# Transformer trunk with gated linear attention and differential attention branches

A Trainium2 kernel in Tile, and a series of changes to it. Each change is traced through the code, then its result is given.

Each layer runs over units of 512 rows. `prep_gen` normalises, transposes and modulates the input into `hhi` and `hlo`, `dense_gen` issues the seven input projections and the output projection, `gla_gen` runs the gated linear scan, and `qk_gen` and `attn_gen` serve four differential attention heads. `run_streams` interleaves these generators by a model clock and by `need` and `done` events, taking the first ready one in its list, and this fixes the order of the code. Matmuls go to PSUM banks under the tags `acc`, `sc`, `tp` and `po`; the scalar and vector engines evacuate them, and the projections and scores are kept precise by splitting operands into a high and a low part. Semaphores are generated, and each tag's slots pass from tile to tile in the order of first writes.

## The inputs

The reference program's inputs, by name, type and shape:

~~~text
x: float32 [1, 2048, 1024]
c: float32 [1, 1024]
w_ada: float32 [2, 1024, 3072]
b_ada: float32 [2, 3072]
norm_g: float32 [2, 1024]
w_in: float32 [2, 1024, 3600]
conv_w: float32 [2, 4, 1024]
w_gk: float32 [2, 16, 256]
b_gk: float32 [2, 256]
gla_norm_g: float32 [2, 128]
qn_g: float32 [2, 64]
kn_g: float32 [2, 64]
lam_q1: float32 [2, 64]
lam_k1: float32 [2, 64]
lam_q2: float32 [2, 64]
lam_k2: float32 [2, 64]
diff_norm_g: float32 [2, 128]
w_out: float32 [2, 1024, 1024]
~~~

## The kernel

This version passes the check below.

~~~python
import math
from contextlib import ExitStack
import concourse.bass as bass
import concourse.tile as tile
from concourse import mybir
from concourse.masks import make_identity
from concourse._compat import with_exitstack
F32 = mybir.dt.float32
F32R = mybir.dt.float32r
BF16 = mybir.dt.bfloat16
AF = mybir.ActivationFunctionType
ALU = mybir.AluOpType
AX = mybir.AxisListType
PSUM = bass.MemoryType.PSUM
DRAM = bass.MemoryType.DRAM
P = 128
D = 1024
KT = D // P
UT = 512
TT = UT // P
CH = 64
EPS = 1e-6
NEG = -1e30
C_GQ, C_GV, C_GLR, C_GZ, C_D = 0, 512, 1024, 1040, 1552
@with_exitstack
def trunk_kernel(ctx, tc, x, c, w_ada, b_ada, norm_g, w_in, conv_w, w_gk, b_gk, gla_norm_g,
                 qn_g, kn_g, lam_q1, lam_k1, lam_q2, lam_k2, diff_norm_g, w_out, out):
    nc = tc.nc
    L = w_in.shape[0]
    S = x.shape[1]
    NU = S // UT
    xin, outf = x[0], out[0]
    pool = lambda name, bufs, **kw: ctx.enter_context(tc.tile_pool(name=name, bufs=bufs, **kw))
    cst = pool("cst", 1)
    p_h = pool("p_h", 1)
    p_x = pool("p_x", 1)
    p_t = pool("p_t", 4)
    p_raw = pool("p_raw", 4)
    p_w = pool("p_w", 3)
    p_oT = pool("p_oT", 8)
    p_s = pool("p_s", 4)
    p_at = pool("p_at", 2)
    p_kv = pool("p_kv", 5)
    p_q = pool("p_q", 6)
    p_o = pool("p_o", 1)
    p_z = pool("p_z", 2)
    p_sm = pool("p_sm", 4)
    ps_a = pool("ps_a", 4, space=PSUM)
    ps_s = pool("ps_s", 2, space=PSUM)
    ps_t = pool("ps_t", 1, space=PSUM)
    ps_o = pool("ps_o", 1, space=PSUM)
    dram = pool("dram", 1, space=DRAM)
    V, A, G, T = nc.vector, nc.scalar, nc.gpsimd, nc.tensor
    def acc():
        return ps_a.tile([P, 512], F32, tag="acc", name="acc")
    def sc():
        return ps_s.tile([P, 512], F32, tag="sc", name="sc")
    def tp():
        return ps_t.tile([P, 512], F32, tag="tp", name="tp")
    def po():
        return ps_o.tile([P, 512], F32, tag="po", name="po")
    def t2(shape=(P, 512), dt=F32):
        return p_t.tile(list(shape), dt, tag="t2", name="t2")
    ident = cst.tile([P, P], F32, name="ident")
    make_identity(nc, ident)
    ones = cst.tile([P, P], F32, name="ones")
    V.memset(ones, 1.0)
    mhalf = cst.tile([P, 16], F32, name="mhalf")
    V.memset(mhalf, -0.5)
    tri = cst.tile([P, P], F32, name="tri")
    G.memset(tri, 1.0 / 16.0)
    G.affine_select(out=tri, in_=tri, pattern=[[-1, P]], compare_op=ALU.is_gt, fill=0.0, base=0,
                    channel_multiplier=1)
    V.memset(tri[CH:P, 0:CH], 0.0)
    chk = cst.tile([P, 2], F32, name="chk")
    V.memset(chk, 0.0)
    V.memset(chk[0:CH, 0:1], 1.0 / 16.0)
    V.memset(chk[CH:P, 1:2], 1.0 / 16.0)
    mrow = cst.tile([1, P], BF16, name="mrow")
    V.memset(mrow, 0.0)
    V.memset(mrow[:, 0:CH], 1.0)
    mcol = cst.tile([1, CH], BF16, name="mcol")
    V.memset(mcol, NEG)
    R_C, R_N, R_B, R_CW = 0, 8, 8 + 8 * L, 8 + 24 * L
    R_GG, R_Q, R_K, R_DG = 8 + 56 * L, 8 + 57 * L, 8 + 58 * L, 8 + 59 * L
    NR = 8 + 60 * L
    rows = p_s.tile([P, P], F32, tag="s", name="rows")
    if NR < P:
        V.memset(rows, 0.0)
    nc.sync.dma_start(rows[R_C:R_C + 8, :], c.rearrange("o (k p) -> (o k) p", p=P))
    nc.sync.dma_start(rows[R_N:R_N + 8 * L, :], norm_g.rearrange("l (k p) -> (l k) p", p=P))
    for l in range(L):
        nc.sync.dma_start(rows[R_B + 16 * l:R_B + 16 * l + 16, :],
                          b_ada[l, 0:2 * D].rearrange("(k p) -> k p", p=P))
    nc.sync.dma_start(rows[R_CW:R_CW + 32 * L, :], conv_w.rearrange("l j (k p) -> (l j k) p", p=P))
    nc.sync.dma_start(rows[R_GG:R_GG + L, :], gla_norm_g)
    for half in range(2):
        nc.sync.dma_start(rows[R_Q:R_Q + L, half * 64:half * 64 + 64], qn_g)
        nc.sync.dma_start(rows[R_K:R_K + L, half * 64:half * 64 + 64], kn_g)
    nc.sync.dma_start(rows[R_DG:R_DG + L, :], diff_norm_g)
    vec = cst.tile([P, P], F32, name="vec")
    vps = tp()
    T.transpose(vps[:, 0:P], rows, ident)
    V.tensor_copy(vec, vps[:, 0:P])
    cact = cst.tile([P, KT], F32, name="cact")
    A.activation(cact, vec[:, R_C:R_C + KT], AF.Tanh, scale=0.5)
    V.scalar_tensor_tensor(cact, cact, 1.0, vec[:, R_C:R_C + KT], op0=ALU.add, op1=ALU.mult)
    V.tensor_scalar(cact, cact, 0.5, None, op0=ALU.mult)
    class Layer:
        pass
    layers = []
    for l in range(L):
        y = Layer()
        y.lam_init = 0.8 - 0.6 * math.exp(-0.3 * l)
        y.G = cst.tile([P, 1], F32, name=f"G{l}")
        V.scalar_tensor_tensor(y.G, vec[:, R_Q + l:R_Q + l + 1], 0.125, vec[:, R_K + l:R_K + l + 1],
                               op0=ALU.mult, op1=ALU.mult)
        y.gg = cst.tile([P, 1], F32, name=f"gg{l}")
        V.tensor_scalar(y.gg, vec[:, R_GG + l:R_GG + l + 1], 0.5, None, op0=ALU.mult)
        y.dg = cst.tile([P, 1], F32, name=f"dg{l}")
        V.tensor_scalar(y.dg, vec[:, R_DG + l:R_DG + l + 1], 0.5 * (1.0 - y.lam_init), None, op0=ALU.mult)
        y.cw = lambda j, ct, l=l: vec[:, R_CW + 32 * l + 8 * j + ct:R_CW + 32 * l + 8 * j + ct + 1]
        lm = t2((P, 4, 64))
        for i, v_ in enumerate((lam_q1, lam_k1, lam_q2, lam_k2)):
            nc.sync.dma_start(lm[:, i, :], v_[l:l + 1, :].broadcast_to([P, 64]))
        V.tensor_tensor(lm[:, 0, :], lm[:, 0, :], lm[:, 1, :], op=ALU.mult)
        V.tensor_tensor(lm[:, 1, :], lm[:, 2, :], lm[:, 3, :], op=ALU.mult)
        l2 = p_sm.tile([P, 2], F32, tag="l2", name="l2", bufs=1)
        V.tensor_reduce(l2, lm[:, 0:2, :], axis=AX.X, op=ALU.add)
        A.activation(l2, l2, AF.Exp)
        y.nlam = cst.tile([P, 1], F32, name=f"nlam{l}")
        V.tensor_tensor(y.nlam, l2[:, 1:2], l2[:, 0:1], op=ALU.subtract)
        V.tensor_scalar(y.nlam, y.nlam, y.lam_init, None, op0=ALU.subtract)
        layers.append(y)
    def gate_weights(l):
        y = layers[l]
        y.wgk = cst.tile([33, 256], F32, tag="wgk", name=f"wgk{l}")
        nc.sync.dma_start(y.wgk[0:16, :], w_gk[l])
        nc.sync.dma_start(y.wgk[16:32, :], w_gk[l])
        nc.sync.dma_start(y.wgk[32:33, :], b_gk[l:l + 1, :])
        y.wglr = cst.tile([P, KT, 32], F32R, tag="wglr", name=f"wglr{l}")
        gr = t2((P, KT, 16))
        nc.sync.dma_start(gr, w_in[l, :, C_GLR:C_GLR + 16].rearrange("(k p) n -> p k n", p=P))
        V.tensor_copy(y.wglr[:, :, 0:16], gr)
        V.tensor_tensor(y.wglr[:, :, 16:32], gr, y.wglr[:, :, 0:16].bitcast(F32), op=ALU.subtract)
    def ada_part(l, part, wait):
        y = layers[l]
        if part < 2:
            ps = None
        else:
            y.gate = cst.tile([P, D], F32, tag="gate", name=f"gate{l}")
            nc.sync.dma_start(y.gate, b_ada[l:l + 1, 2 * D:3 * D].broadcast_to([P, D]))
        sv = None
        for hf in range(2):
            am = p_x.tile([P, 512], F32, tag="am", name="am", bufs=1)
            for k in range(KT):
                wr = p_raw.tile([P, 512], F32, tag="raw", name="wr")
                nc.sync.dma_start(wr, w_ada[l, k * P:(k + 1) * P, part * D + hf * 512:part * D + hf * 512 + 512])
                if k == 0:
                    V.tensor_scalar(am, wr, cact[:, k:k + 1], None, op0=ALU.mult)
                else:
                    V.scalar_tensor_tensor(am, wr, cact[:, k:k + 1], am, op0=ALU.mult, op1=ALU.add)
                yield ("pe", 0, wait)
            ps = sc()
            if part < 2:
                for j in range(4):
                    T.matmul(ps[:, 2 * j:2 * j + 1], am[:, j * P:(j + 1) * P], ones[:, 0:1], start=True, stop=True)
                c0 = R_B + 16 * l + 8 * part + 4 * hf
                if hf == 0:
                    sv = cst.tile([P, KT], F32, name=f"mod{l}_{part}")
                V.tensor_tensor(sv[:, 4 * hf:4 * hf + 4], ps[:, 0:8].rearrange("p (k o) -> p k o", o=2)[:, :, 0],
                                vec[:, c0:c0 + 4], op=ALU.add)
            else:
                T.matmul(ps, ones, am, start=True, stop=True)
                sl = y.gate[:, hf * 512:hf * 512 + 512]
                V.tensor_tensor(sl, ps, sl, op=ALU.add)
            yield ("pe", 0.9, 1.0)
        if part == 0:
            y.B = sv
        elif part == 1:
            y.A = cst.tile([P, KT], F32, name=f"A{l}")
            V.scalar_tensor_tensor(y.A, sv, 1.0, vec[:, R_N + 8 * l:R_N + 8 * l + 8], op0=ALU.add, op1=ALU.mult)
        done("ada", l, part)
    def ada_first():
        y = layers[0]
        am = p_h.tile([P, 2 * D], F32, tag="hlo", name="am0")
        for k in range(KT):
            wr = p_s.tile([P, 2 * D], F32, tag="s", name="wr0")
            nc.sync.dma_start(wr, w_ada[0, k * P:(k + 1) * P, 0:2 * D])
            if k == 0:
                V.tensor_scalar(am, wr, cact[:, k:k + 1], None, op0=ALU.mult)
            else:
                V.scalar_tensor_tensor(am, wr, cact[:, k:k + 1], am, op0=ALU.mult, op1=ALU.add)
        ps = sc()
        for j in range(2 * KT):
            T.matmul(ps[:, 2 * j:2 * j + 1], am[:, j * P:(j + 1) * P], ones[:, 0:1], start=True, stop=True)
        sv = cst.tile([P, 2 * KT], F32, name="mod0")
        V.tensor_tensor(sv, ps[:, 0:4 * KT].rearrange("p (k o) -> p k o", o=2)[:, :, 0],
                        vec[:, R_B:R_B + 2 * KT], op=ALU.add)
        y.B = sv[:, 0:KT]
        y.A = cst.tile([P, KT], F32, name="A0")
        V.scalar_tensor_tensor(y.A, sv[:, KT:2 * KT], 1.0, vec[:, R_N:R_N + KT], op0=ALU.add, op1=ALU.mult)
        done("ada", 0, 1)
    state = {}
    events = {}
    clock = [0.0]
    def done(*ev):
        events[ev] = clock[0]
    def need(*ev, lag=0.0):
        return ("need", ev, lag)
    def pe(cost, wait=0.0):
        return ("pe", cost, wait)
    def run_streams(streams):
        st = [dict(g=g, ready=0.0, need=None) for g in streams]
        while st:
            for e in st:
                if e["need"] is not None:
                    ev, lag = e["need"]
                    if ev not in events or clock[0] < events[ev] + lag:
                        continue
                    e["need"] = None
                if e["ready"] > clock[0]:
                    continue
                try:
                    y = next(e["g"])
                except StopIteration:
                    st.remove(e)
                    break
                if y[0] == "need":
                    e["need"] = (y[1], y[2])
                else:
                    clock[0] += y[1]
                    e["ready"] = clock[0] + y[2]
                break
            else:
                nxt = []
                for e in st:
                    if e["need"] is not None:
                        ev, lag = e["need"]
                        if ev in events:
                            nxt.append(max(events[ev] + lag, e["ready"]))
                    else:
                        nxt.append(e["ready"])
                assert nxt, [e["need"] for e in st]
                clock[0] = max(min(nxt), clock[0]) + 1e-6
    def split_w(raw):
        hi = p_w.tile([P, 512], F32R, tag="whi", name="whi")
        lo = p_w.tile([P, 512], F32R, tag="wlo", name="wlo")
        A.copy(hi, raw)
        G.tensor_tensor(lo, raw, hi.bitcast(F32), op=ALU.subtract)
        return hi, lo
    def load_w(src, n=None):
        raw = p_raw.tile([P, 512], F32, tag="raw", name="raw")
        dst = raw if n is None else raw.rearrange("p (g n) -> p g n", n=n)
        nc.sync.dma_start(dst, src)
        return raw
    def silu2(dst, ps, shape=(P, 512)):
        th = t2(shape)
        A.activation(th, ps, AF.Tanh, scale=0.5)
        V.scalar_tensor_tensor(dst, th, 1.0, ps, op0=ALU.add, op1=ALU.mult)
    def prep_gen(l, u, xsrc):
        y = layers[l]
        key = l * NU + u
        if key:
            yield need("free_h", key)
        for pr in range(TT // 2):
            xs = []
            for i in range(2):
                t = 2 * pr + i
                xt = p_q.tile([P, D], F32, tag="q", name="xt")
                nc.sync.dma_start(xt, xsrc(u)[t * P:(t + 1) * P, :])
                ss = p_sm.tile([P, 1], F32, tag="xss", name="xss")
                junk = t2((P, D), BF16)
                A.activation(junk, xt, AF.Square, accum_out=ss)
                V.tensor_scalar(ss, ss, 1.0 / D, EPS, op0=ALU.mult, op1=ALU.add)
                rs = p_sm.tile([P, 1], F32, tag="xrs", name="xrs")
                G.tensor_tensor(rs, ss, mhalf[:, 0:1], op=ALU.pow)
                V.tensor_scalar(xt, xt, rs, None, op0=ALU.mult)
                xs.append(xt)
            if pr == 0:
                if key == 0:
                    yield pe(0)
                yield need("ada", l, 1)
                state["hhi"] = p_h.tile([P, KT, UT], F32R, tag="hhi", name="hhi")
                state["hlo"] = p_h.tile([P, KT, UT], F32R, tag="hlo", name="hlo")
            else:
                yield pe(0, 8)
            hhi, hlo = state["hhi"], state["hlo"]
            for kk in range(KT // 2):
                ps = tp() if kk % 2 else sc()
                for j in range(2):
                    k = 2 * kk + j
                    for i in range(2):
                        T.transpose(ps[:, j * 256 + i * P:j * 256 + i * P + P], xs[i][:, k * P:(k + 1) * P], ident)
                hf = t2()
                for j in range(2):
                    k = 2 * kk + j
                    A.activation(hf[:, j * 256:j * 256 + 256], ps[:, j * 256:j * 256 + 256], AF.Identity,
                                 scale=y.A[:, k:k + 1], bias=y.B[:, k:k + 1])
                hi = hhi[:, 2 * kk:2 * kk + 2, pr * 256:pr * 256 + 256]
                lo = hlo[:, 2 * kk:2 * kk + 2, pr * 256:pr * 256 + 256]
                hv = hf.rearrange("p (j n) -> p j n", j=2)
                V.tensor_copy(hi, hv)
                V.tensor_tensor(lo, hv, hi.bitcast(F32), op=ALU.subtract)
                yield pe(0.44, 1.2)
        done("h", key)
    def proj_T(l, col, banks):
        hhi, hlo = state["hhi"], state["hlo"]
        for k in range(KT):
            hi, lo = split_w(load_w(w_in[l, k * P:(k + 1) * P, col:col + 512]))
            for j in range(4):
                cs = slice(j * P, (j + 1) * P)
                if k == 0:
                    banks.append(acc())
                T.matmul(banks[j], hi[:, cs], hhi[:, k, :], start=(k == 0), stop=False)
                T.matmul(banks[j], hi[:, cs], hlo[:, k, :], start=False, stop=False)
                T.matmul(banks[j], lo[:, cs], hhi[:, k, :], start=False, stop=(k == KT - 1))
                yield pe(0.65)
    def mm3(bank, ahi, alo, hi, lo, first, last):
        T.matmul(bank, ahi, hi, start=first, stop=False)
        T.matmul(bank, ahi, lo, start=False, stop=False)
        T.matmul(bank, alo, hi, start=False, stop=last)
    def proj_N(load, banks):
        hhi, hlo = state["hhi"], state["hlo"]
        for k in range(KT):
            hi, lo = split_w(load(k))
            for t in range(TT):
                ts_ = slice(t * P, (t + 1) * P)
                if k == 0:
                    banks.append(acc())
                mm3(banks[t], hhi[:, k, ts_], hlo[:, k, ts_], hi, lo, k == 0, k == KT - 1)
                yield pe(0.65)
    def to_oT(blocks, gain):
        ps = tp()
        for t in range(TT):
            T.transpose(ps[:, t * P:(t + 1) * P], blocks[t], ident)
        o2 = p_oT.tile([P, UT], F32, tag="oT", name="oT")
        A.activation(o2, ps, AF.Copy, scale=gain)
        return o2
    GL = {}
    def conv_evac(l, u, grp, banks):
        y = layers[l]
        halo = state["halo"]
        res = []
        for j in range(4):
            ct = 4 * grp + j
            ub = p_t.tile([P, UT + 4], F32, tag="ub", name="ub", bufs=2)
            V.tensor_copy(ub[:, 0:3], halo[:, ct, :])
            A.copy(ub[:, 3:3 + UT], banks[j])
            V.tensor_copy(halo[:, ct, :], ub[:, UT:UT + 3])
            cv = t2()
            V.tensor_scalar(cv, ub[:, 0:UT], y.cw(0, ct), None, op0=ALU.mult)
            for tap in range(1, 4):
                V.scalar_tensor_tensor(cv, ub[:, tap:tap + UT], y.cw(tap, ct), cv, op0=ALU.mult, op1=ALU.add)
            if ct < 2:
                dst = GL["qT"][:, ct, :]
            else:
                dst = p_q.tile([P, UT], F32, tag="qk", name="uT", bufs=4)
            silu2(dst, cv)
            res.append(dst)
        return res
    def gla_gen(l, u):
        y = layers[l]
        key = l * NU + u
        yield need("h", key, lag=2.0)
        hhi, hlo = state["hhi"], state["hlo"]
        if u == 0:
            state["halo"] = cst.tile([P, 8, 3], F32, tag="halo", name=f"halo{l}")
            V.memset(state["halo"], 0.0)
            s0 = p_sm.tile([P, 2, P], F32, tag="S", name="S", bufs=4)
            V.memset(s0, 0.0)
            state["S"] = s0
        gps = sc()
        for k in range(KT):
            T.matmul(gps[0:32, :], y.wglr[:, k, :], hhi[:, k, :], start=(k == 0), stop=False)
            T.matmul(gps[0:32, :], y.wglr[:, k, :], hlo[:, k, :], start=False, stop=(k == KT - 1))
        gT = p_q.tile([33, 512], F32, tag="qk", name="gT", bufs=4)
        V.memset(gT[32:33, :], 1.0)
        V.tensor_copy(gT[0:32, :], gps[0:32, :])
        yield pe(3.5, 1.5)
        la = p_q.tile([P, TT, 256], F32, tag="q", name="la")
        for pr in range(2):
            yp = sc()
            for i in range(2):
                t = 2 * pr + i
                T.matmul(yp[:, i * 256:i * 256 + 256], gT[:, t * P:(t + 1) * P], y.wgk, start=True, stop=True)
            e1 = t2()
            A.activation(e1, yp, AF.Abs)
            A.activation(e1, e1, AF.Exp, scale=-1.0)
            A.activation(e1, e1, AF.Ln, bias=1.0)
            V.scalar_tensor_tensor(la[:, 2 * pr:2 * pr + 2, :].rearrange("p a n -> p (a n)"), yp, 0.0, e1,
                                   op0=ALU.min, op1=ALU.subtract)
        yield pe(1.8, 6.5)
        E = p_q.tile([P, TT, 256], F32, tag="q", name="E")
        for pr in range(2):
            bp = sc()
            for i in range(2):
                t = 2 * pr + i
                T.matmul(bp[:, i * 256:i * 256 + 256], tri, la[:, t, :], start=True, stop=True)
            A.activation(E[:, 2 * pr:2 * pr + 2, :].rearrange("p a n -> p (a n)"), bp, AF.Exp)
        yield pe(1.8)
        ap_ = tp()
        for pair in range(2):
            for t in range(TT):
                o_ = pair * 8 + 2 * t
                T.matmul(ap_[:, o_:o_ + 2], la[:, t, pair * P:pair * P + P], chk, start=True, stop=True)
        a_sb = p_sm.tile([P, 2, 8], F32, tag="a_sb", name="a_sb", bufs=2)
        A.activation(a_sb.rearrange("p a n -> p (a n)"), ap_[:, 0:16], AF.Exp)
        GL["qT"] = p_q.tile([P, 2, UT], F32, tag="q", name="qT")
        qT = GL["qT"]
        yield pe(1.8)
        done("gate", key)
        yield need("conv", key, 0, lag=8.0)
        cvs = GL["cv0"]
        vN = p_o.tile([P, TT, 512], F32, tag="osb", name="vN")
        def tr(src):
            ps = tp()
            for t in range(TT):
                T.transpose(ps[:, t * P:(t + 1) * P], src[:, t * P:(t + 1) * P], ident)
            return ps.rearrange("p (t n) -> p t n", t=TT)
        for j in range(2):
            pv = tr(cvs[2 + j])
            ek = E[:, :, j * P:(j + 1) * P]
            V.tensor_tensor(ek, pv, ek, op=ALU.mult)
            yield pe(0.44, 3.0)
        done("ktr", key)
        yield need("conv", key, 1, lag=5.0)
        cvs = GL["cv1"]
        for j in range(4):
            pv = tr(cvs[j])
            A.copy(vN[:, :, j * P:(j + 1) * P], pv)
            yield pe(0.44, 3.0)
        done("vtr", key)
        Sp = state["S"]
        ss = p_sm.tile([P, TT, 4], F32, tag="gss", name="gss", bufs=2)
        wv = p_sm.tile([P, TT, 4], F32, tag="gw", name="gw", bufs=2)
        osb = vN
        for t in range(TT):
            Ss = []
            for par in range(2):
                cidx = 2 * t + par
                rs = slice(par * CH, par * CH + CH)
                up = sc()
                for hd in range(4):
                    hs = slice((hd % 2) * 64, (hd % 2) * 64 + 64)
                    T.matmul(up[hs, (hd // 2) * P:(hd // 2) * P + P], E[rs, t, hd * 64:hd * 64 + 64],
                             vN[rs, t, hd * P:(hd + 1) * P], start=True, stop=True)
                Sn = p_sm.tile([P, 2, P], F32, tag="S", name="Sn", bufs=4)
                for pair in range(2):
                    V.scalar_tensor_tensor(Sn[:, pair, :], Sp[:, pair, :], a_sb[:, pair, cidx:cidx + 1],
                                           up[:, pair * P:pair * P + P], op0=ALU.mult, op1=ALU.add)
                Sp = Sn
                Ss.append(Sn)
                yield pe(0.87, 0.9)
            for i in range(2):
                ops_ = po()
                hs = slice(i * 64, i * 64 + 64)
                for par in range(2):
                    c0 = (2 * t + par) * CH
                    for pair in range(2):
                        T.matmul(ops_[par * CH:par * CH + CH, pair * P:(pair + 1) * P], qT[hs, pair, c0:c0 + CH],
                                 Ss[par][hs, pair, :], start=True, stop=True)
                sq = p_t.tile([P, 256], F32, tag="sq", name="sq", bufs=2)
                A.activation(sq, ops_[:, 0:256], AF.Square)
                sl = ss[:, t, 2 * i:2 * i + 2]
                V.tensor_reduce(sl, sq.rearrange("p (a n) -> p a n", a=2), axis=AX.X, op=ALU.add)
                V.tensor_scalar(sl, sl, 1.0 / P, 4096.0 * EPS, op0=ALU.mult, op1=ALU.add)
                G.tensor_tensor(wv[:, t, 2 * i:2 * i + 2], sl, mhalf[:, 0:2], op=ALU.pow)
                V.tensor_tensor(osb[:, t, :].rearrange("p (a b n) -> p b a n", b=2, n=P)[:, i],
                                ops_[:, 0:256].rearrange("p (a n) -> p a n", n=P),
                                wv[:, t, 2 * i:2 * i + 2].unsqueeze(2).to_broadcast([P, 2, P]), op=ALU.mult)
                yield pe(0.87, 3.0)
        state["S"] = Sp
        GL["osb"] = osb
        done("scan", key)
        yield need("gz", key, lag=3.0)
        for hd in range(4):
            oTs[key, hd] = to_oT([osb[:, t, hd * P:(hd + 1) * P] for t in range(TT)], y.gg)
            yield pe(0.44, 1.5)
        done("oT", key, 0)
    KD = [[dram.tile([P, 2, UT], F32, name=f"kd{u}_{h}") for h in range(4)] for u in range(NU - 1)]
    VD = [[dram.tile([P, TT, P], F32, name=f"vd{u}_{h}") for h in range(4)] for u in range(NU - 1)]
    XD = [dram.tile([UT, D], F32, name=f"xd{u}") for u in range(NU)]
    oTs = {}
    HD = {}
    def head_evac(l, u, hd, banks):
        key = l * NU + u
        ss = p_sm.tile([P, TT, 4], F32, tag="qss", name="qss", bufs=2)
        rq = p_sm.tile([P, TT, 4], F32, tag="rq", name="rq", bufs=2)
        sz = p_z.tile([P, TT, P], F32, tag="z", name="z")
        Vt = p_kv.tile([P, TT, P], F32, tag="V", name="Vt")
        qk = []
        for t in range(TT):
            rw = p_t.tile([P, 256], F32, tag="rw", name="rw", bufs=4)
            A.copy(rw, banks[t][:, 0:256])
            th = p_t.tile([P, P], F32, tag="th", name="th", bufs=2)
            A.activation(th, banks[t][:, 384:512], AF.Tanh, scale=0.5)
            V.scalar_tensor_tensor(sz[:, t, :], th, 1.0, banks[t][:, 384:512], op0=ALU.add, op1=ALU.mult)
            A.copy(Vt[:, t, :], banks[t][:, 256:384])
            sq = p_t.tile([P, 256], F32, tag="sq", name="sq", bufs=2)
            A.activation(sq, rw, AF.Square)
            V.tensor_reduce(ss[:, t, :], sq.rearrange("p (a n) -> p a n", a=4), axis=AX.X, op=ALU.add)
            V.tensor_scalar(ss[:, t, :], ss[:, t, :], 1.0 / 64, EPS, op0=ALU.mult, op1=ALU.add)
            G.tensor_tensor(rq[:, t, :], ss[:, t, :], mhalf[:, 0:4], op=ALU.pow)
            n = p_q.tile([P, 4, 2, 64], F32, tag="qk", name="qk", bufs=4)
            V.tensor_tensor(n, rw.rearrange("p (a n) -> p a n", a=4).unsqueeze(2)
                            .to_broadcast([P, 4, 2, 64]),
                            rq[:, t, :].unsqueeze(2).unsqueeze(3).to_broadcast([P, 4, 2, 64]), op=ALU.mult)
            qk.append(n)
        HD[key, hd] = (qk, Vt, sz)
    def qk_gen(l, u, hd):
        y = layers[l]
        key = l * NU + u
        yield need("hev", key, hd, lag=6.0)
        qk, Vt, sz = HD.pop((key, hd))
        qh = p_q.tile([P, 2, UT], F32R, tag="q", name="qh")
        ql = p_q.tile([P, 2, UT], F32R, tag="q", name="ql")
        Kt = p_kv.tile([P, 2, UT], F32R, tag="K", name="Kt")
        for g in range(4):
            ps = tp()
            for t in range(TT):
                T.transpose(ps[:, t * P:(t + 1) * P], qk[t][:, g].rearrange("p a n -> p (a n)"), ident)
            if g < 2:
                A.activation(qh[:, g, :], ps, AF.Copy, scale=y.G)
                V.scalar_tensor_tensor(ql[:, g, :], ps, y.G, qh[:, g, :].bitcast(F32), op0=ALU.mult, op1=ALU.subtract)
            else:
                A.copy(Kt[:, g - 2, :], ps)
                V.tensor_tensor(Kt[64:128, g - 2, :], ps[64:128, :], Kt[64:128, g - 2, :].bitcast(F32), op=ALU.subtract)
            yield pe(0.44, 1.5)
        if u < NU - 1:
            nc.sync.dma_start(KD[u][hd], Kt.bitcast(F32))
            nc.sync.dma_start(VD[u][hd], Vt)
        HD[key, hd, "q"] = (qh, ql, Kt, Vt, sz)
        done("qkT", key, hd)
    def attn_gen(l, u, hd):
        y = layers[l]
        key = l * NU + u
        yield need("qkT", key, hd)
        qh, ql, Kt, Vt, sz = HD.pop((key, hd, "q"))
        Ks, Vs = [], []
        for j in range(u):
            a = p_kv.tile([P, 2, UT], F32R, tag="K", name="Kj")
            nc.sync.dma_start(a.bitcast(F32), KD[j][hd])
            b = p_kv.tile([P, TT, P], F32, tag="V", name="Vj")
            nc.sync.dma_start(b, VD[j][hd])
            Ks.append(a)
            Vs.append(b)
        Ks.append(Kt)
        Vs.append(Vt)
        q_s, q_l, q_t = {}, {}, {}
        def scores(qt, m):
            nk = u * UT + (qt + 1) * P
            qs = slice(qt * P, qt * P + P)
            if m == 0:
                q_l[qt] = p_sm.tile([P, 2], F32, tag="ls", name="ls")
            ls = q_l[qt]
            s = p_s.tile([P, S], F32, tag="s", name="s")
            mx = p_sm.tile([P, 4], F32, tag="mx", name="mx")
            for j in range(u + 1):
                n = UT if j < u else (qt + 1) * P
                ps = sc()
                T.matmul(ps[:, 0:n], qh[:, m, qs], Ks[j][:, m, 0:n], start=True, stop=False)
                T.matmul(ps[:, 0:n], ql[:, m, qs], Ks[j][:, m, 0:n], start=False, stop=(j < u))
                if j == u:
                    T.matmul(ps[:, n - CH:n], mrow, mcol, start=False, stop=True)
                V.tensor_scalar(s[:, j * UT:j * UT + n], ps[:, 0:n], -1.0, None if j == 0 else mx[:, j - 1:j],
                                op0=ALU.mult, op1=ALU.min, accum_out=mx[:, j:j + 1])
                yield pe(max(n * 0.00085, 0.22), 0.2)
            A.activation(s[:, 0:nk], s[:, 0:nk], AF.Exp, scale=-1.0, bias=mx[:, u:u + 1],
                         accum_out=ls[:, m:m + 1])
            q_s[qt, m] = s
            if m == 1:
                r = p_sm.tile([P, 2], F32, tag="r", name="r")
                V.reciprocal(r[:, 0:1], ls[:, 1:2])
                V.scalar_tensor_tensor(r[:, 0:1], r[:, 0:1], y.nlam, ls[:, 0:1], op0=ALU.mult, op1=ALU.mult)
                V.scalar_tensor_tensor(r[:, 1:2], ls[:, 0:1], EPS, ls[:, 0:1], op0=ALU.mult, op1=ALU.mult)
                at, b = q_s.pop((qt, 0)), q_s.pop((qt, 1))
                for c0 in range(0, nk, 512):
                    c1 = min(nk, c0 + 512)
                    V.scalar_tensor_tensor(at[:, c0:c1], b[:, c0:c1], r[:, 0:1], at[:, c0:c1],
                                           op0=ALU.mult, op1=ALU.add)
                q_t[qt] = (at, r, clock[0] + 0.6 + 0.00083 * nk + 0.4 + 0.5 + 0.8)
        def pv(qt):
            at, r, t0 = q_t.pop(qt)
            nk = u * UT + (qt + 1) * P
            qs = slice(qt * P, qt * P + P)
            nb = nk // P
            o_ = po()[:, 0:P]
            if t0 > clock[0]:
                yield pe(0, t0 - clock[0])
            prev = None
            def mmv(g0, w, aT):
                for i in range(w):
                    T.matmul(o_, aT[:, i * P:(i + 1) * P], Vs[g0 // 4][:, i, :],
                             start=(g0 + i == 0), stop=(g0 + i == nb - 1))
            for g0 in range(0, nb, 4):
                w = min(4, nb - g0)
                ps = tp()
                for i in range(w):
                    T.transpose(ps[:, i * P:(i + 1) * P], at[:, (g0 + i) * P:(g0 + i + 1) * P], ident)
                aT = p_at.tile([P, 512], F32, tag="aT", name="aT")
                A.copy(aT[:, 0:w * P], ps[:, 0:w * P])
                yield pe(0.11 * w, 0 if prev else 0.9)
                if prev:
                    mmv(*prev)
                    yield pe(0.22 * prev[1], 0.2)
                prev = (g0, w, aT)
            if nb > 4:
                yield pe(0, 0.7)
            mmv(*prev)
            yield pe(0.22 * prev[1])
            junk = p_t.tile([P, P], F32, tag="th", name="junk", bufs=2)
            ss = p_sm.tile([P, 2], F32, tag="oss", name="oss")
            A.activation(junk, o_, AF.Square, accum_out=ss[:, 0:1])
            V.scalar_tensor_tensor(ss[:, 1:2], ss[:, 0:1], 1.0 / P, r[:, 1:2], op0=ALU.mult, op1=ALU.add)
            wq = p_sm.tile([P, 1], F32, tag="wq", name="wq")
            G.tensor_tensor(wq, ss[:, 1:2], mhalf[:, 0:1], op=ALU.pow)
            V.scalar_tensor_tensor(sz[:, qt, :], o_, wq, sz[:, qt, :], op0=ALU.mult, op1=ALU.mult)
        seq = [(qt, m) for qt in range(TT) for m in range(2)]
        order = [("s", 0), ("s", 1), ("s", 2), ("s", 3)]
        for qt in range(TT):
            order.append(("c", qt))
            for x_ in (2 * qt + 4, 2 * qt + 5):
                if x_ < 2 * TT:
                    order.append(("s", x_))
        for k_, i in order:
            if k_ == "s":
                yield from scores(*seq[i])
            else:
                yield from pv(i)
        yield pe(0, 3.5)
        oTs[key, 4 + hd] = to_oT([sz[:, t, :] for t in range(TT)], y.dg)
        yield pe(0.44)
        done("oT", key, 4 + hd)
        done("attn", key, hd)
    def src_in(u):
        return xin[u * UT:(u + 1) * UT, :]
    def src_d(u):
        return XD[u]
    def dst_out(u):
        return outf[u * UT:(u + 1) * UT, :]
    def io(l):
        return (src_in if l == 0 else src_d), (dst_out if l == L - 1 else src_d)
    def dense_gen(l, u):
        y = layers[l]
        key = l * NU + u
        yield need("h", key, lag=2.0)
        def gla_proj(grp):
            banks = []
            yield from proj_T(l, C_GQ + 512 * grp, banks)
            if grp == 0:
                yield need("gate", key)
            else:
                yield need("ktr", key)
            GL[f"cv{grp}"] = conv_evac(l, u, grp, banks)
            done("conv", key, grp)
        def head_proj(hd):
            def ld(k):
                src = w_in[l, k * P:(k + 1) * P, C_D:C_D + 2048].rearrange("p (g n) -> p g n", n=512)
                return load_w(src[:, :, hd * P:hd * P + P], n=P)
            banks = []
            yield from proj_N(ld, banks)
            if hd == LAST:
                done("free_h", key + 1)
            if hd >= 1:
                yield need("qkT", key, hd - 1)
            if hd >= 2:
                yield need("attn", key, hd - 2)
            head_evac(l, u, hd, banks)
            done("hev", key, hd)
        def gate_proj():
            banks = []
            yield from proj_N(lambda k: load_w(w_in[l, k * P:(k + 1) * P, C_GZ:C_GZ + 512]), banks)
            if LAST == 4:
                done("free_h", key + 1)
            yield need("scan", key)
            osb = GL["osb"]
            for t in range(TT):
                sz = t2()
                silu2(sz, banks[t])
                G.tensor_tensor(osb[:, t, :], osb[:, t, :], sz, op=ALU.mult)
            done("gz", key)
        LAST = 4
        for it in (0, 4, 1, 2, 5, 3, 6):
            if it < 4:
                yield from head_proj(it)
            elif it < 6:
                yield from gla_proj(it - 4)
            else:
                yield from gate_proj()
        xsrc, xdst = io(l)
        for hf in range(2):
            cs = slice(hf * 512, hf * 512 + 512)
            banks = []
            for n_, k in enumerate((4, 5, 6, 0, 1, 2, 3, 7)):
                yield need("oT", key, 0 if k < 4 else k, lag=0.8)
                if n_ == 4:
                    rt = p_o.tile([P, TT, 512], F32, tag="osb", name="rt")
                    nc.sync.dma_start(rt, xsrc(u)[:, cs].rearrange("(t p) n -> p t n", p=P))
                raw = load_w(w_out[l, k * P:(k + 1) * P, cs])
                hi, lo = split_w(raw)
                oh = p_oT.tile([P, UT], F32R, tag="oh", name="oh", bufs=2)
                ol = p_oT.tile([P, UT], F32R, tag="ol", name="ol", bufs=2)
                A.copy(oh, oTs[key, k])
                V.tensor_tensor(ol, oTs[key, k], oh.bitcast(F32), op=ALU.subtract)
                for t in range(TT):
                    ts_ = slice(t * P, (t + 1) * P)
                    if n_ == 0:
                        banks.append(acc())
                    mm3(banks[t], oh[:, ts_], ol[:, ts_], hi, lo, n_ == 0, n_ == KT - 1)
                    yield pe(0.65)
            yield need("ada", l, 2)
            xo = xdst(u)[:, cs].rearrange("(t p) n -> p t n", p=P)
            for t in range(TT):
                gy = t2()
                V.tensor_tensor(gy, banks[t], y.gate[:, cs], op=ALU.mult)
                G.tensor_tensor(rt[:, t, :], gy, rt[:, t, :], op=ALU.add)
                if t % 2:
                    nc.sync.dma_start(xo[:, t - 1:t + 1, :], rt[:, t - 1:t + 1, :])
        done("x", key)
    def chain(*gens):
        for g in gens:
            yield from g
    def attn_stream():
        for l in range(L):
            for u in range(NU):
                for hd in range(4):
                    yield from attn_gen(l, u, hd)
    def qk_stream():
        for l in range(L):
            for u in range(NU):
                for hd in range(4):
                    yield from qk_gen(l, u, hd)
    def gla_stream():
        for l in range(L):
            for u in range(NU):
                yield from gla_gen(l, u)
    def prep_stream():
        for l in range(L):
            for u in range(NU):
                if l > 0:
                    yield need("x", (l - 1) * NU + u)
                yield from pg if l == u == 0 else prep_gen(l, u, io(l)[0])
    def dense_stream():
        for l in range(L):
            for u in range(NU):
                yield from dense_gen(l, u)
    def ada_stream():
        yield need("h", 0)
        yield need("conv", 0, 1)
        yield from ada_part(0, 2, 0.0)
        for l in range(1, L):
            yield need("h", (l - 1) * NU + max(NU - 3, 0))
            yield from ada_part(l, 0, 4.0)
            yield from ada_part(l, 1, 4.0)
            yield need("gate", l * NU - 1)
            gate_weights(l)
            yield need("x", l * NU - 1)
            yield from ada_part(l, 2, 1.0)
    done("free_h", 0)
    if True:
        gate_weights(0)
        pg = prep_gen(0, 0, src_in)
        next(pg)
        ada_first()
        run_streams([qk_stream(), attn_stream(), gla_stream(), prep_stream(), ada_stream(), dense_stream()])
_INS = ['x', 'c', 'w_ada', 'b_ada', 'norm_g', 'w_in', 'conv_w', 'w_gk', 'b_gk', 'gla_norm_g', 'qn_g', 'kn_g',
        'lam_q1', 'lam_k1', 'lam_q2', 'lam_k2', 'diff_norm_g', 'w_out']
def kernel(**inputs):
    import numpy as _np
    import concourse.bacc as _bacc
    import concourse.tile as _tile
    from concourse import mybir as _mybir
    from concourse.bass_utils import run_bass_kernel_spmd as _run
    nc = _bacc.Bacc("TRN2", target_bir_lowering=False, num_devices=1, dynamic_dma_scratch_size=1024)
    arrays, args = {}, []
    for name in _INS:
        a = _np.ascontiguousarray(inputs[name])
        arrays[f"in_{name}_dram"] = a
        args.append(nc.dram_tensor(f"in_{name}_dram", a.shape, _mybir.dt.from_np(a.dtype), kind="ExternalInput").ap())
    shape = inputs['x'].shape
    args.append(nc.dram_tensor("out_0_dram", shape, _mybir.dt.float32, kind="ExternalOutput").ap())
    with _tile.TileContext(nc) as tc:
        trunk_kernel(tc, *args)
    r = _run(nc, [arrays], core_ids=[0])
    return r.results[0]["out_0_dram"]
~~~

## The check

Each version is built for the chip and then run in the instruction-level simulator with its race detector on. The run must end, and the outputs must be finite and agree with the reference within bounds. A version can fail by a data race (a PSUM bank conflict among them), a semaphore race, a deadlock, NaN or inf, wrong values, a read of memory that it has not written, or a refusal by the build. The simulator fills memory that was never written with NaN and refuses most reads of bytes that still belong to an earlier tile. Tile gives a tile its slot at its first write; tiles of one tag take their slots in the order in which the code first writes them, while other ready work may be reordered; a deadlock over slots is found when the kernel is built.

## Change 1, to the kernel above

~~~diff
--- before.py
+++ after.py
@@ -660,8 +660,10 @@
                 return load_w(src[:, :, hd * P:hd * P + P], n=P)
             banks = []
             yield from proj_N(ld, banks)
-            if hd == LAST:
+            if hd == 3:
                 done("free_h", key + 1)
+            if hd == 1:
+                yield need("vtr", key)
             if hd >= 1:
                 yield need("qkT", key, hd - 1)
             if hd >= 2:
@@ -671,8 +673,6 @@
         def gate_proj():
             banks = []
             yield from proj_N(lambda k: load_w(w_in[l, k * P:(k + 1) * P, C_GZ:C_GZ + 512]), banks)
-            if LAST == 4:
-                done("free_h", key + 1)
             yield need("scan", key)
             osb = GL["osb"]
             for t in range(TT):
@@ -680,14 +680,13 @@
                 silu2(sz, banks[t])
                 G.tensor_tensor(osb[:, t, :], osb[:, t, :], sz, op=ALU.mult)
             done("gz", key)
-        LAST = 4
-        for it in (0, 4, 1, 2, 5, 3, 6):
-            if it < 4:
-                yield from head_proj(it)
-            elif it < 6:
-                yield from gla_proj(it - 4)
-            else:
-                yield from gate_proj()
+        yield from head_proj(0)
+        yield from gla_proj(0)
+        yield from gla_proj(1)
+        yield from head_proj(1)
+        yield from head_proj(2)
+        yield from gate_proj()
+        yield from head_proj(3)
         xsrc, xdst = io(l)
         for hf in range(2):
             cs = slice(hf * 512, hf * 512 + 512)
~~~

The change reorders `dense_gen` so that both `gla_proj` groups follow head 0 and `gate_proj` precedes head 3, moves `free_h` to head 3, and makes head 1 wait for `vtr`. Two things are to be checked: whether every read of `hhi` and `hlo` is issued before `free_h` is signalled, and whether the `uT` tiles' readers are issued before `head_evac` for head 1 reuses their `qk` slots.

The readers of `hhi` and `hlo` after `prep_gen` are the `gps` matmuls of `gla_gen` and the seven projections of `dense_gen`. Head 3 is now the seventh, and `done("free_h", key + 1)` stands after its `yield from proj_N(ld, banks)`. The `gps` matmuls precede `done("gate", key)`, which `gla_proj(0)` awaits; the output projection reads `oh`, `ol` and its weights instead. The next unit's `prep_gen` stands at `yield need("free_h", key)`, so its new tiles are written after every reader in code order.

Tag `qk` has 4 slots. `gla_proj(0)` writes two `uT` tiles, and `gla_proj(1)` waits for `ktr`, which follows their transposes, before it writes four more. `need("vtr", key)` then holds `head_evac` for head 1 until the four `tr(cvs[j])` calls, the only readers, are issued.

On that path `gla_gen` awaits `h` and the two `conv` events, all signalled before `head_proj(1)` begins. The `osb` slot for `vN` comes from the previous unit's `rt`, whose stores precede this unit's projections. No wait points back at head 1.

Verdict: it passes the check.

Result: the version passed the check.

## Change 2, to the kernel above

~~~diff
--- before.py
+++ after.py
@@ -681,7 +681,7 @@
                 G.tensor_tensor(osb[:, t, :], osb[:, t, :], sz, op=ALU.mult)
             done("gz", key)
         LAST = 4
-        for it in (0, 4, 1, 2, 5, 3, 6):
+        for it in (0, 1, 4, 2, 5, 3, 6):
             if it < 4:
                 yield from head_proj(it)
             elif it < 6:
~~~

The change moves head 1's projection and evacuation ahead of `gla_proj(0)` in `dense_gen`, leaving the rest of the order as it was. Two things are to be checked: whether head 1's `qk` tiles are released to the `uT` tiles of `conv_evac` without a circular wait, and whether `qT`, first written after head 1's evacuation, gets a `q` slot beside `E` and the `qh` and `ql` tiles.

Tag `qk` has 4 slots, and `head_evac` for head 1 fills them with `n` tiles. Their readers are the transposes in the four `g` steps of `qk_gen`, which starts 6.0 after `hev`. `dense_stream()` is last in the list of `run_streams`, so it steps only while `qk_gen` is not ready: at most 10 steps of 0.65 in that lag and 3 in each of three waits of 1.5, which is 19. The first `uT` write stands after the 32 steps of `proj_T`. All reads of `n` precede it, and `qk_gen` awaits nothing from `gla_proj(0)`.

Tag `q` has 6 slots. `gla_proj(0)` waits for `gate`, which follows the `ap_` matmuls, so `la` has no reader left when `conv_evac` writes `qT`. The `xt` tiles ended before `done("h", key)`, and the previous unit's `qh` and `ql` ended before the `oT` that its `dense_gen` awaited. At most `E` and the pairs of heads 0 and 1 are live, five tiles, and `qT` is the sixth. Head 2's pair follows `need("attn", key, hd - 2)`, which ends head 0's.

Verdict: it passes the check.

Result: the version passed the check.

## Change 3, on top of change 1

~~~diff
--- before.py
+++ after.py
@@ -34,16 +34,16 @@
     cst = pool("cst", 1)
     p_h = pool("p_h", 1)
     p_x = pool("p_x", 1)
-    p_t = pool("p_t", 4)
+    p_t = pool("p_t", 6)
     p_raw = pool("p_raw", 4)
     p_w = pool("p_w", 3)
     p_oT = pool("p_oT", 8)
     p_s = pool("p_s", 4)
     p_at = pool("p_at", 2)
     p_kv = pool("p_kv", 5)
-    p_q = pool("p_q", 6)
+    p_q = pool("p_q", 4)
     p_o = pool("p_o", 1)
-    p_z = pool("p_z", 2)
+    p_z = pool("p_z", 3)
     p_sm = pool("p_sm", 4)
     ps_a = pool("ps_a", 4, space=PSUM)
     ps_s = pool("ps_s", 2, space=PSUM)
~~~

The change raises the default buffer count of `p_t` from 4 to 6 and of `p_z` from 2 to 3, and lowers that of `p_q` from 6 to 4. Two things are to be checked: whether `prep_gen`'s `xt` tiles get `q` slots beside `la`, `E` and `qT`, and whether `qk_gen` gets slots for `qh` and `ql` without holding the `tp` bank that the releasing work needs.

The next unit's `prep_gen` starts at `free_h`. `gate_proj` precedes head 3 and waits for `scan`, so `la`, `E` and `qT` have no readers left by then. `free_h` awaits no attention but head 0's, though. In a unit with several earlier ones, head 2's attention, with its `8 * (u + 1)` score steps, is still running, and its `qh` and `ql` plus the first two `xt` fill the 4 slots of `q`.

The first pair's four `pe(0.44, 1.2)` steps span 6.56, and `qk_gen` for head 3 comes 6.0 after `hev`, behind their last transposes. The two `xt` give their slots to head 3's `qh` and `ql`, so `tp` is not held up.

The second `xt` pair breaks. All 4 slots now belong to heads 2 and 3. Head 2's come free after its last scores, and head 3's attention follows head 2's. The second pair's transposes, 8 later, stand before those scores, and their `sc` tile must be written first. `xt` waits for the scores, the scores for that `sc`, and that `sc` for `xt`: a deadlock.

Verdict: it deadlocks.

Result: the version deadlocked.

~~~text
DeadlockException: Deadlock detected!
Tile gate1_14409 (needed by I-14410, InstDMACopy from kernel.py::152) is waiting for a slot of tag 'gate' of pool 'cst' (bufs=1); all of that tag's slots are held by gate0_1271.
Tile ub_14978 (needed by I-14979, InstTensorCopy from kernel.py::348) is waiting for a slot of tag 'ub' (without tag= or offset=, a tile's tag is its name) of pool 'p_t' (bufs=2); all of that tag's slots are held by ub_14954, ub_14966.
Tile rt_14305 (needed by I-14306, InstDMACopy from kernel.py::698) is waiting for a slot of tag 'osb' of pool 'p_o' (bufs=1); all of that tag's slots are held by rt_13770.
Tile Vj_13644 (needed by I-13645, InstDMACopy from kernel.py::545) is waiting for a slot of tag 'V' of pool 'p_kv' (bufs=5); all of that tag's slots are held by Vj_12795, Vj_12799, Vj_12803, Vt_12260, Vt_13157.
[cut]
~~~

## Change 4, to the kernel above

~~~diff
--- before.py
+++ after.py
@@ -680,8 +680,8 @@
                 silu2(sz, banks[t])
                 G.tensor_tensor(osb[:, t, :], osb[:, t, :], sz, op=ALU.mult)
             done("gz", key)
-        LAST = 4
-        for it in (0, 4, 1, 2, 5, 3, 6):
+        LAST = 3
+        for it in (0, 4, 5, 1, 2, 6, 3):
             if it < 4:
                 yield from head_proj(it)
             elif it < 6:
~~~

The change reorders `dense_gen` to head 0, both `gla_proj` groups, heads 1 and 2, `gate_proj`, then head 3, and sets `LAST` to 3. Two things are to be checked: whether the transposes reading the second group's `uT` tiles are issued before `head_evac` for head 1 takes their `qk` slots, and whether `free_h` follows the last read of `hhi` and `hlo`.

`gla_proj(1)` writes four `uT` tiles, all the `qk` slots, and `head_evac` for head 1 reuses them after the 32 steps of `proj_N`. `gla_gen` is already waiting, because `conv_evac` for group 1 follows `need("ktr", key)`. It resumes 5.0 after `("conv", key, 1)`, and its four `tr(cvs[j])` calls are separated by waits of 3.0. `dense_stream()` is last in the list of `run_streams` and steps only while `gla_gen` is not ready: at most 8 steps of 0.65 in the lag and 5 in each of three waits, 23 of the 32. The fourth set of transposes is therefore issued before `head_evac` writes any `n`, and every `uT` has its last reader earlier in code order.

The nested functions read `LAST` when they run, and it is 3 before the loop starts. `gate_proj` skips its `done`, and `head_proj(3)` signals `free_h` after its `proj_N`, the seventh and last input projection. The `gps` matmuls, the other readers after `prep_gen`, precede `done("gate", key)`, which `gla_proj(0)` awaited. The new `hhi` and `hlo` follow every read.

Verdict: it passes the check.

Result: the version passed the check.
